# A change to a kernel

A Trainium2 kernel in raw Bass. Each change is traced through the code before it is run; then its result is given, and at the end why.

## The inputs

From the reference program:

~~~python
D_MODEL = 1024
BATCH = 1
SEQ = 256
DEPTH = 2
HEAD_DIM = 64
CONV_CH = 256
CONV_K = 31
SC_CH = 256
SC_K = 3
SWA_Q_HEADS = 4
SWA_KV_HEADS = 2
WINDOW = 128
BLOCK = 128
FOX_HEADS = 4
N_BUCKETS = 32
MAX_DISTANCE = 128
D_FF = 2816
N_BRANCH = 4
EPS = 1e-6
NEG_INF = -1e30
SWA_COLS = (SWA_Q_HEADS + 2 * SWA_KV_HEADS) * HEAD_DIM
FOX_COLS = 3 * FOX_HEADS * HEAD_DIM + FOX_HEADS
_SIZES = (CONV_CH, CONV_CH,
          SC_CH, SC_CH, SC_CH,
          SWA_Q_HEADS * HEAD_DIM, SWA_KV_HEADS * HEAD_DIM, SWA_KV_HEADS * HEAD_DIM,
          FOX_HEADS * HEAD_DIM, FOX_HEADS * HEAD_DIM, FOX_HEADS * HEAD_DIM, FOX_HEADS,
          N_BRANCH * D_MODEL)
SPLITS = tuple(int(s) for s in np.cumsum(_SIZES)[:-1])
IN_COLS = int(sum(_SIZES))
DEPTH_2 = 4
N_MIXERS = 3
MEM_LEN = 256
DA_HEADS = 8
DA_QK_DIM = 64
DA_V_DIM = 2 * DA_QK_DIM
Q_BLOCK = 128
REL_BUCKETS = 32
REL_MAX_DIST = 128
HG_EXPAND = 128
HG_HEADS = D_MODEL // HG_EXPAND
HG_V_DIM = D_MODEL // HG_HEADS
def setup_inputs(seed=0):
    out = dict(first_inputs(seed))
    for name, value in second_inputs(seed + 1).items():
        if name != "x":
            out[name + "_2"] = value
    return out
def setup_inputs(seed=0):
    import zlib
    import numpy as np
    out = dict(_drawn_inputs(seed))
    spreads = {}
    factors = {'conf_ln_b': 3.394,
     'swa_q_norm': 5.982,
     'swa_k_norm': 6.171,
     'swa_sink': 3.17,
     'fox_q_norm': 4.54,
     'fox_k_norm': 4.076,
     'norm_cross_2': 8.0,
     'norm_ffn_2': 3.164,
     'norm_mem_2': 8.0,
     'norm_final_2': 2.804,
     'da_lk1_2': 4.837,
     'da_lk2_2': 8.0,
     'da_subln_2': 4.53,
     'hg_lower_bounds_2': 6.729,
     'hg_onorm_2': 7.809,
     'sg_vnorm_2': 8.0}
    for name, (base, spread) in spreads.items():
        noise = np.random.default_rng([zlib.crc32(name.encode()), seed]).standard_normal(out[name].shape)
        drawn = base * np.exp(spread * noise) if base else spread * noise
        out[name] = __import__('jax').numpy.asarray(drawn.astype(out[name].dtype))
    for name, factor in factors.items():
        out[name] = (out[name] * factor).astype(out[name].dtype)
    return out
~~~

## The kernel

This version passes the check below. Parts that the changes do not touch are left out, as marked.

~~~python
import math
import numpy as np
import concourse.bass as bass
from concourse import mybir
F32 = mybir.dt.float32
F32R = mybir.dt.float32r
I32 = mybir.dt.int32
ALU = mybir.AluOpType
ACT = mybir.ActivationFunctionType
AX = mybir.AxisListType
P = 128
T = 256
TB = T // P
D = 1024
KD = D // P
DFF = 2816
FP = DFF // 256
UW = 2048
RING = 5
# ... lines 20 to 22 left out
CK, SK = 31, 3
NB = 32
PERIOD = 384
EPS = 1e-6
NEG = -1e30
# ... lines 28 to 34 left out
UNITS = L1 * (2 * 3 * FP + 34) + sum({"diff": 16, "hgrn": 20, "sgu": 12}[m] + 16 + 3 * FP for m in MIXERS)
# ... lines 36 to 53 left out
PCOL, NPAR = param_columns()
# ... lines 55 to 57 left out
def shape_constants():
# ... lines 59 to 82 left out
    for n, last in enumerate((128, 256)):
        row = np.where((dist >= 0) & (dist < last), bucket, NB)
        hot[row, n * PERIOD + np.arange(PERIOD)] = 1.0
    return c, hot
def build(nc, w_units, params_d, consts_d, hot_d, rel_d, x_d, mem_d, ws_d, bs_d, out_d,
          table_d, units=UNITS, stop_after=None):
# ... lines 89 to 95 left out
    raw = sb("raw", RING * UW)
    wl = sb("wl", RING * UW, F32R, offset=at[0] - 4 * RING * UW)
    wh = sb("wh", RING * UW, F32R)
    x = sb("x", KD * T)
    acts_at = at[0]
    ah = sb("ah", KD * T, F32R)
    al = sb("al", KD * T, F32R)
# ... lines 103 to 105 left out
    par = sb("par", NPAR)
# ... lines 107 to 117 left out
    def w(name, first, width, dt=F32):
# ... lines 119 to 124 left out
    sp = w("sp", 1088, 2 * (SK - 1 + T))
# ... lines 126 to 160 left out
    onehot = w("onehot", 10480, 2 * PERIOD)
    rel = w("rel", 11248, 16)
    trow = w("trow", 11264, 2 * PERIOD)
    def chunks(t, n=KD):
        return t[:, 0:n * T].rearrange("p (c t) -> p c t", c=n)
    def pcol(name, c=0, width=1, rows=P):
        first, size = PCOL[name]
        assert c + width <= size
        return par[0:rows, first + c:first + c + width]
    def ccol(name):
        first, size = CCOL[name]
        return con[:, first:first + size]
    ident = ccol("ident")
    G = [nc.alloc_psum_tensor(f"G{i}", [P, 512], F32) for i in range(4)]
    S = [nc.alloc_psum_tensor(f"S{i}", [P, 1024], F32) for i in range(2)]
    sem = {}
    def semaphore(name):
        sem[name] = nc.alloc_semaphore(name)
        return sem[name]
    raw_landed = [semaphore(f"raw_landed{i}") for i in range(RING)]
    high_ready = semaphore("high_ready")
# ... lines 182 to 187 stand in the diff
    memory_in = semaphore("memory_in")
    ones_ready = semaphore("ones_ready")
# ... lines 190 to 199 left out
    acts_ready = semaphore("acts_ready")
# ... lines 201 to 219 left out
    mixed_in = semaphore("mixed_in")
    vec_to_pe = semaphore("vec_to_pe")
    pe_to_vec = semaphore("pe_to_vec")
# ... lines 223 to 225 left out
    table_out = semaphore("table_out")
    bias_in = semaphore("bias_in")
    trow_ready = semaphore("trow_ready")
# ... lines 229 to 233 left out
    class Seen:
        def __init__(self):
            self.taken, self.given, self.last = {}, {}, None
        def next(self, s, k=1):
            self.taken[s.name] = self.taken.get(s.name, 0) + k
            return self.taken[s.name]
        def one(self, s):
            self.given[s.name] = self.given.get(s.name, 0) + 1
            self.last = s
            return 1
        def sofar(self, s):
            return self.given[s.name]
        def latest(self):
            return self.last, self.given[self.last.name]
# ... lines 248 to 262 left out
    def groups_cross():
        return [dict(nk=T, turn=range(4)) for g in range(2)]
# ... lines 265 to 278 stand in the diff
                    sp.wait_ge(unit_done, RING * i + (j + 1 - RING))
                    sp.dma_start(raw[:, j * UW:(j + 1) * UW], w_units[i * RING + j, :, :])\
                        .then_inc(raw_landed[j], 16)
            for c2 in range(KD // 2):
                sp.wait_ge(result, c2 + 1)
                sp.dma_start(out_d[:, 512 * c2:512 * (c2 + 1)], full[:, 512 * c2:512 * (c2 + 1)])\
                    .then_inc(stored, 16)
            sp.wait_ge(stored, 16 * (KD // 2))
        @block.gpsimd
        def _(pool):
            def low(n, j):
                pool.wait_ge(high_ready, n + 1)
# ... lines 291 to 297 stand in the diff
        def _(pe):
            c = Seen()
            unit = [0]
            gbank, sbank = [0], [0]
            expect = {}
            gfree, sfree = {}, {}
            def bank(ring, nxt, free, by, signals=1):
# ... lines 305 to 308 left out
                expect[by.name] = expect.get(by.name, 0) + signals
                free[k] = (by, expect[by.name])
                return ring[k % len(ring)]
            def g_bank(by):
                return bank(G, gbank, gfree, by)
            def s_bank(by, signals=1):
                return bank(S, sbank, sfree, by, signals)
            def g_bank_until(by, count):
                k = gbank[0]
                gbank[0] += 1
                if k - len(G) in gfree:
                    pe.wait_ge(*gfree[k - len(G)])
                gfree[k] = (by, count)
                return G[k % len(G)]
            def wcut(t, j, first, width):
                return t[:, j * UW + first:j * UW + first + width]
# ... lines 325 to 330 left out
            def features(out, j, xh, xl, fcs=2, col=256):
                for fc in range(fcs):
                    for k in range(KD):
                        parts = [(wcut(wh, j, k * 256 + fc * P, P), wcut(wl, j, k * 256 + fc * P, P),
# ... lines 335 to 344 stand in the diff
                        ins = product(out[:, fc * 256:fc * 256 + T], parts, k == 0 and fc == 0, k == KD - 1,
                                      skip_group_check=True)
                return ins
            def tokens_by_input(out, j, xh, xl, acts):
                for k in range(KD):
                    if k % 2 == 0:
                        pe.wait_ge(acts, c.next(acts))
                    for tb in range(TB):
                        a = k * T + tb * P
                        parts = [(xh[:, a:a + P], xl[:, a:a + P], wcut(wh, j, k * 256, 256), wcut(wl, j, k * 256, 256))]
# ... lines 355 to 357 left out
            def tokens(out, j, xh, xl, first=0, width=256, base=0):
                for tb in range(TB):
                    parts = [(xh[:, k * T + tb * P:k * T + tb * P + P], xl[:, k * T + tb * P:k * T + tb * P + P],
                              wcut(wh, j, k * 256 + first, width), wcut(wl, j, k * 256 + first, width))
# ... lines 362 to 364 left out
            def projection(count, by, xh, xl, acts=None, kind="features"):
                for u in range(count):
                    j = unit[0] % RING
                    out = g_bank(by)
                    pe.wait_ge(low_ready, unit[0] + 1)
                    first = acts if u == 0 else None
                    if kind == "features" and first is not None:
                        ins = features_by_input(out, j, xh, xl, first)
                    elif kind == "features":
                        ins = features(out, j, xh, xl)
                    elif first is not None:
                        ins = tokens_by_input(out, j, xh, xl, first)
                    else:
                        ins = tokens(out, j, xh, xl)
# ... lines 379 to 388 left out
            def keep_warm(n):
                k = gbank[0]
                if k - len(G) in gfree:
                    pe.wait_ge(*gfree[k - len(G)])
                for _ in range(n):
                    pe.matmul(G[k % len(G)][:, 0:P], ones[:, 0:P], ones[:, 0:P], start=True, stop=True)
# ... lines 395 to 411 left out
            def ffn(memory=False):
                n0 = unit[0]
                s0, v0 = expect.get("silu_ready", 0), c.taken.get("gated_ready", 0)
                g0 = gbank[0]
# ... lines 416 to 424 stand in the diff
                for u in range(2 * FP):
                    if u < 4:
                        free = gfree.get(g0 + u - 4)
                    else:
                        free = (silu_ready, s0 + u // 2 - 1) if u % 2 == 0 else (gated_ready, v0 + u // 2 - 1)
# ... lines 430 to 435 stand in the diff
                unit[0] += 2 * FP
                gbank[0] += 2 * FP
                expect["silu_ready"] = s0 + FP
                for k in range(4):
                    u = 2 * FP - 4 + k
# ... lines 441 to 446 stand in the diff
                    pe.wait_ge(gated_ready, u + (r0 + 1))
                    pe.wait_ge(low_ready, n + 1)
                    for kt in range(2):
                        for dc in range(KD):
                            out = y[dc // 4][:, (dc % 4) * T:(dc % 4 + 1) * T]
                            parts = [(wcut(wh, j, kt * D + dc * P, P), wcut(wl, j, kt * D + dc * P, P),
                                      gh[:, src + kt * T:src + kt * T + T],
                                      gl[:, src + kt * T:src + kt * T + T])]
                            ins = product(out, parts, first and kt == 0 and dc % 2 == 0,
                                          last and kt == 1, skip_group_check=True)
                    ins.then_inc(unit_done, 1)
                for u in range(FP - 2):
                    down((n1 + u) % RING, u, n1 + u, u * 512, u == 0, False)
                pe.wait_ge(gated_ready, r0 + FP)
                pe.wait_ge(low_ready, n1 + FP)
                for pair in range(KD // 2):
                    for u in (FP - 2, FP - 1):
                        j = (n1 + u) % RING
                        for dc in (2 * pair, 2 * pair + 1):
                            out = y[dc // 4][:, (dc % 4) * T:(dc % 4 + 1) * T]
                            parts = [(wcut(wh, j, kt * D + dc * P, P), wcut(wl, j, kt * D + dc * P, P),
# ... lines 468 to 503 left out
            def head_norm(src):
# ... lines 505 to 513 left out
                for half in range(2):
                    out = s_bank(copied)
                    for k in range(4):
                        hot = ident[0:KD, 4 * half + k:4 * half + k + 1].to_broadcast([KD, P])
                        ins = pe.matmul(out[:, k * T:(k + 1) * T], hot, root[0:KD, 0:T], start=True, stop=True)
                    ins.then_inc(pe_to_vec, 1)
# ... lines 520 to 528 left out
            def mix1(l):
                projection(1, copied, ah, al, acts_ready)
                projection(1, act_out, ah, al)
# ... lines 532 to 534 left out
                for k in range(KD):
                    ins = pe.matmul(out[0:4, 0:T], sp[:, 4 * k:4 * k + 4], x[:, k * T:(k + 1) * T],
                                    start=k == 0, stop=k == KD - 1)
                ins.then_inc(pe_to_vec, 1)
                projection(4, copied, ah, al)
                keys, both = g_bank(copied), g_bank(copied)
                pe.wait_ge(low_ready, unit[0] + 1)
                j = unit[0] % RING
                features(keys, j, ah, al, fcs=1)
                tokens(both, j, ah, al).then_inc(unit_done, 1)
# ... lines 545 to 547 left out
                def branch_part(k):
# ... lines 549 to 553 left out
                    pe.wait_ge(low_ready, unit[0] + 1)
                    j = unit[0] % RING
                    pe.wait_ge(acts_ready, c.next(acts_ready))
# ... lines 557 to 577 left out
                for first, last in ((0, 4), (4, 7)):
# ... lines 579 to 584 left out
                    ins.then_inc(pe_to_vec, 1)
# ... lines 586 to 629 left out
            def diff(i):
# ... lines 631 to 679 left out
                pe.matmul(out[:, 0:2], ones[0:HD, 0:P], small[0:HD, 16:18], start=True, stop=True)\
                    .then_inc(pe_to_vec, 1)
                projection(2, copied, ah, al)
                projection(2, copied, ah, al, kind="tokens")
                for p in range(4):
# ... lines 685 to 697 left out
                    if p < 2:
                        projection(1, copied, ah, al)
# ... lines 700 to 702 left out
                projection(4, x_ready, oh, ol, acts_ready)
            def hgrn(i):
                projection(2, copied, ah, al, acts_ready)
                row_sums()
                projection(2, copied, ah, al)
                projection(4, act_out, ah, al)
                projection(4, mem_copied, mh, ml)
                projection(4, copied, ah, al, kind="tokens")
                projection(4, act_out, ah, al)
# ... lines 712 to 717 left out
                ins.then_inc(pe_to_vec, 1)
                keep_warm(WARM["gating"])
                for _ in LEVELS:
                    pe.wait_ge(vec_to_pe, c.next(vec_to_pe))
                    for half in range(2):
# ... lines 723 to 727 left out
                        ins.then_inc(pe_to_vec, 1)
                    keep_warm(WARM["level"])
                pe.wait_ge(vec_to_pe, c.next(vec_to_pe))
                for half in range(2):
# ... lines 732 to 742 left out
                    ins.then_inc(pe_to_vec, 1)
                head_norm(he)
                projection(4, x_ready, hoh, hol, acts_ready)
            def sgu(i):
                projection(2, act_out, ah, al, acts_ready, kind="tokens")
                row_sums()
                projection(2, act_out, ah, al, kind="tokens")
                projection(4, act_out, ah, al)
                projection(2, mem_copied, mh, ml)
                pe.wait_ge(vec_to_pe, c.next(vec_to_pe))
                for n in range(2):
# ... lines 754 to 757 left out
                    ins.then_inc(pe_to_vec, 1)
                projection(2, mem_copied, mh, ml)
                projection(4, x_ready, soh, sol, acts_ready)
            def cross(i):
                projection(2, copied, ah, al, acts_ready)
                row_sums()
                projection(2, copied, ah, al)
# ... lines 765 to 786 left out
                cuts = c.taken[acts_ready.name]
                for half in range(2):
                    for g in range(2):
                        if half == 0:
                            pe.wait_ge(turned_in, c.next(turned_in, TB))
                        out = g_bank(mixed_in) if g == 0 else g_bank_until(acts_ready, cuts + 2 * half + 2)
                        for n in range(4):
                            f = 4 * half + n
                            ins = pv(out[:, n * P:(n + 1) * P],
                                     lambda b: vc[:, b * D + f * P:b * D + (f + 1) * P],
# ... lines 797 to 810 stand in the diff
                if kind != "ffn" and not consts[0]:
                    pe.wait_ge(consts_in, 16)
# ... lines 813 to 817 left out
        def _(act):
            c = Seen()
            unit = [0]
# ... lines 821 to 827 stand in the diff
            def s_next():
                sbank[0] += 1
                return S[(sbank[0] - 1) % len(S)]
            def high(n, j, turn):
                act.wait_ge(raw_landed[j], 16 * turn + 16)
                act.activation(wh[:, j * UW:(j + 1) * UW], raw[:, j * UW:(j + 1) * UW], ACT.Copy)\
                    .then_inc(high_ready, 1)
            def step(k=1):
                for _ in range(k):
# ... lines 837 to 839 left out
                    elif n < units:
                        high(n, n % RING, n // RING)
# ... lines 842 to 852 left out
            def first_high(n):
                act.wait_ge(raw_landed[n], 16)
                act.activation(wh[:, n * UW:(n + 1) * UW], raw[:, n * UW:(n + 1) * UW], ACT.Copy)\
                    .then_inc(high_ready, 1)
            def cut_input(gain):
                if inputs_read[0]:
                    act.wait_ge(unit_done, inputs_read[0])
                for k in range(KD // 2):
                    act.wait_ge(x_ready, c.next(x_ready))
                    for q in (2 * k, 2 * k + 1):
# ... lines 863 to 874 stand in the diff
                    act.activation(to, x[:, k * 512:(k + 1) * 512], ACT.Square)\
                        .then_inc(input_squared, c.one(input_squared))
                if not unit[0]:
                    for n in range(2, LEAD):
                        first_high(n)
                if unit[0] + LEAD < units:
                    high(unit[0] + LEAD, (unit[0] + LEAD) % RING, (unit[0] + LEAD) // RING)
# ... lines 882 to 901 left out
            def cut(dst=ah, pairs=range(KD // 2), src=full):
                for k in pairs:
                    act.wait_ge(full_ready, c.next(full_ready))
                    act.activation(dst[:, k * 512:(k + 1) * 512], src[:, k * 512:(k + 1) * 512],
                                          ACT.Copy).then_inc(acts_high, c.one(acts_high))
# ... lines 907 to 917 left out
            def passed(count):
                step(count)
                gbank[0] += count
            def copy_memory(n, u, values=False):
                act.wait_ge(unit_done, n + 1)
                bank = g_next()
                if values:
                    to = vc[:, :].rearrange("p (b n) -> p b n", b=2)[:, :, u * 256:(u + 1) * 256]
                    ins = act.activation(to, bank[:, :].rearrange("p (b n) -> p b n", b=2), ACT.Copy)
                else:
                    ins = act.activation(kc[:, u * 512:(u + 1) * 512], bank[:, :], ACT.Copy)
# ... lines 929 to 932 left out
            def out_units():
                owed[0] = KD // 2
                gbank[0] += KD // 2
            def ffn(gain, memory=False):
                cut_input(gain)
                if memory:
                    act.dma_start(memx[:, :], mem_d).then_inc(memory_in, 16)
# ... lines 940 to 947 stand in the diff
                    if u:
                        high(n + LEAD, (n0 + u + LEAD) % RING, turn_a)
                    act.wait_ge(scaled, p + (m0 + 1))
                    if wait:
                        act.wait_ge(gated, p + (v0 - 1))
                    s = (u // 2) % 2
# ... lines 954 to 959 stand in the diff
                    if memory and u == 8:
                        act.wait_ge(memory_in, 16)
# ... lines 962 to 971 left out
                gbank[0] += 2 * FP
                c.next(gated, FP)
                c.next(scaled, FP)
                sbank[0] += 2
# ... lines 976 to 978 left out
            def exps(groups, sink=None, scale=1.0):
                def exp(g):
# ... lines 981 to 990 left out
                        ins = act.activation(small[:, half + 12:half + 16], small[:, half + 12:half + 16],
                                             ACT.Exp)
# ... lines 993 to 999 stand in the diff
                    act.dma_start(to[:, h * T:(h + 1) * T], rows[:, 0:T]).then_inc(bias_in, 16)
            def mix1(l):
# ... lines 1002 to 1006 left out
                short = S[sbank[0] % len(S)][:, 512:1024]
# ... lines 1008 to 1017 left out
                act.activation(bh[:, 512:1024], short, ACT.Copy).then_inc(acts_high, c.one(acts_high))
# ... lines 1019 to 1022 left out
                gbank[0] += 1
# ... lines 1024 to 1030 left out
                def branch_part(k):
                    step()
                    if PARTS[k % 5] == "out":
                        sbank[0] += 2
# ... lines 1035 to 1039 left out
                def cut_gated(u):
                    act.wait_ge(full_ready, c.next(full_ready))
                    act.activation(bh[:, u * 512:(u + 1) * 512], gates[12 + u][:, :], ACT.Copy)\
# ... lines 1043 to 1045 left out
                sbank[0] += 1
# ... lines 1047 to 1051 left out
                sbank[0] += 2
                branch_part(4)
                shaped = S[sbank[0] % len(S)][:, 512:1024]
# ... lines 1055 to 1061 left out
                act.activation(bh[:, 0:512], shaped, ACT.Copy).then_inc(acts_high, c.one(acts_high))
# ... lines 1063 to 1069 left out
                for g, spec in enumerate(groups_mix1()):
# ... lines 1071 to 1073 left out
                    gbank[0] += spec["nk"] // P + 1
# ... lines 1075 to 1142 left out
            def cross(i):
# ... lines 1144 to 1153 left out
                gbank[0] += 2 * TB
                oh3 = chunks(oh)
                for half in range(2):
                    for g in range(2):
                        bank = g_next()
                        act.wait_ge(heads_out, c.next(heads_out))
                        act.activation(oh3[:, 4 * half:4 * half + 4, g * P:(g + 1) * P],
                                       bank[:, :].rearrange("p (c t) -> p c t", c=4), ACT.Copy)\
                            .then_inc(acts_high, c.one(acts_high))
                out_units()
            def hgrn(i):
# ... lines 1165 to 1190 left out
                sbank[0] += 1
# ... lines 1192 to 1197 left out
                sbank[0] += 2 * len(LEVELS) + 2
# ... lines 1199 to 1203 left out
                sbank[0] += 2
# ... lines 1205 to 1207 left out
            def sgu(i):
                cut_input(f"norm_mix{i}")
                act.dma_start(swt[:, :], ws_d).then_inc(bias_in, 16)
                act.dma_start(sbs[:, :], bs_d.to_broadcast([P, 1024])).then_inc(bias_in, 16)
# ... lines 1212 to 1233 left out
                sbank[0] += 2
                step(2)
                inputs_read[0] = unit[0]
                cut(soh)
# ... lines 1238 to 1261 stand in the diff
            def s_next():
                sbank[0] += 1
                return S[(sbank[0] - 1) % len(S)]
            def step(k=1):
                unit[0] += k
            def bc(ap, n):
                return ap.unsqueeze(2).to_broadcast([ap.shape[0], ap.shape[1], n])
            flag = small[:, 92:93]
            def low(k, src, dsth, dstl):
                dve.wait_ge(acts_high, c.next(acts_high))
                dve.tensor_tensor(dstl[:, k * 512:(k + 1) * 512], src[:, k * 512:(k + 1) * 512],
                                     dsth[:, k * 512:(k + 1) * 512].bitcast(F32), ALU.subtract)\
                    .then_inc(acts_ready, c.one(acts_ready))
# ... lines 1275 to 1293 left out
            def norm(src, gain, dsth=ah, dstl=al, dst=full):
                reciprocal_root(1.0 / D)
                for k in range(KD // 2):
# ... lines 1297 to 1301 left out
                        ins.then_inc(s, c.one(s))
                    dve.wait_ge(*c.latest())
# ... lines 1304 to 1309 stand in the diff
                    for q in (2 * k, 2 * k + 1):
                        ins = dve.scalar_tensor_tensor(al[:, q * T:(q + 1) * T], x[:, q * T:(q + 1) * T],
                                                       pcol(gain, q), ah[:, q * T:(q + 1) * T].bitcast(F32),
                                                       ALU.mult, ALU.subtract)
                    ins.then_inc(acts_ready, c.one(acts_ready))
                for k in range(KD // 2):
# ... lines 1316 to 1322 stand in the diff
                    dve.wait_ge(input_squared, c.next(input_squared))
                    last = k == KD // 2 - 1
                    s = added if last else vec_step
                    dve.tensor_tensor(full[:, 0:512] if last else total, total, full[:, k * 512:(k + 1) * 512],
# ... lines 1327 to 1344 left out
            along = rr[:, 0:T].unsqueeze(1).to_broadcast([P, 2, T])
            def per_token(n):
                return rr[:, T:T + TB].unsqueeze(2).to_broadcast([P, TB, n])
# ... lines 1348 to 1353 left out
            def lows(src=full, dsth=ah, dstl=al):
                for k in range(KD // 2):
                    low(k, src, dsth, dstl)
# ... lines 1357 to 1368 left out
            def passed(count):
                step(count)
                gbank[0] += count
            def residual_units():
                def one(u):
                    step()
                    dve.wait_ge(unit_done, unit[0])
                    xs = x[:, u * 512:(u + 1) * 512]
                    dve.tensor_tensor(xs, g_next()[:, :], xs, ALU.add).then_inc(x_ready, c.one(x_ready))
                update[0] = one
            def first_input(k):
                dve.wait_ge(x_in[k], 16)
# ... lines 1381 to 1402 left out
            def ffn(gain, factor, memory=False):
                r0, s0, v0 = (c.given.get("gated_ready", 0), c.taken.get("silu_ready", 0),
# ... lines 1405 to 1415 stand in the diff
                    s = (u // 2) % 2
                    sg = full[:, s * 512:(s + 1) * 512]
                    gate, value = G[(g0 + u - 1) % 4][:, :], G[(g0 + u) % 4][:, :]
# ... lines 1419 to 1427 left out
                    dve.tensor_copy(to_h, value).then_inc(gated_high, 1)
                    dve.wait_ge(gated_high, p + (h0 + 1))
# ... lines 1430 to 1435 stand in the diff
                        lows(memn, mh, ml)
                for s, k in ((gated_ready, r0), (gated, v0), (gated_high, h0), (scaled, m0), (up_scaled, w0)):
# ... lines 1438 to 1440 left out
                gbank[0] += 2 * FP
                y, done = [s_next(), s_next()], unit[0]
                def one(k):
                    if k < KD // 2 - 1:
                        dve.wait_ge(columns_done, c.next(columns_done))
                    else:
                        dve.wait_ge(unit_done, done)
                    xs = x[:, k * 512:(k + 1) * 512]
                    dve.scalar_tensor_tensor(xs, y[k // 2][:, (k % 2) * 512:(k % 2 + 1) * 512], factor, xs,
                                                ALU.mult, ALU.add).then_inc(x_ready, c.one(x_ready))
# ... lines 1451 to 1524 left out
            def mix1(l):
                cut_input(f"mix_norm{l}")
                dve.tensor_tensor(sp[:, 0:4 * KD].rearrange("p (k h) -> p k h", h=4),
# ... lines 1528 to 1543 left out
                dve.wait_ge(pe_to_vec, c.next(pe_to_vec))
# ... lines 1545 to 1587 left out
                def low_of(src, u):
                    dve.wait_ge(acts_high, c.next(acts_high))
                    dve.tensor_tensor(bl[:, u * 512:(u + 1) * 512], src,
                                      bh[:, u * 512:(u + 1) * 512].bitcast(F32), ALU.subtract)\
                        .then_inc(acts_ready, c.one(acts_ready))
# ... lines 1593 to 1645 left out
                def low_gated(u):
                    low_of(gates[12 + u], u)
                    dve.wait_ge(acts_ready, c.sofar(acts_ready))
# ... lines 1649 to 1651 left out
                dve.wait_ge(pe_to_vec, c.next(pe_to_vec))
# ... lines 1653 to 1655 left out
                for k in range(2):
                    a = acc[:, k * T:(k + 1) * T]
                    s = copied if k else vec_step
                    dve.tensor_tensor(a, a, mean, ALU.subtract).then_inc(s, c.one(s))
# ... lines 1660 to 1667 left out
                for first, last in ((0, 4), (4, 7)):
                    dve.wait_ge(pe_to_vec, c.next(pe_to_vec))
# ... lines 1670 to 1713 left out
                def between(g):
                    for k in range(*BETWEEN[g]):
                        if k == 6:
                            low_of(shaped, 0)
                            dve.wait_ge(acts_ready, c.sofar(acts_ready))
# ... lines 1719 to 1757 left out
            def diff(i):
# ... lines 1759 to 1794 left out
                dve.wait_ge(pe_to_vec, c.next(pe_to_vec))
# ... lines 1796 to 1799 left out
                dve.scalar_tensor_tensor(small[:, 80:81], lam[:, 1:2], -init, small[:, 18:19],
                                         ALU.add, ALU.subtract).then_inc(copied, c.one(copied))
# ... lines 1802 to 1835 left out
                def cut_heads(p):
                    bank = g_next()
                    dve.wait_ge(acts_high, c.next(acts_high))
                    dve.scalar_tensor_tensor(ol[:, p * 512:(p + 1) * 512], bank[:, :], small[:, 81:82],
                                             oh[:, p * 512:(p + 1) * 512].bitcast(F32), ALU.mult, ALU.subtract)\
                        .then_inc(acts_ready, c.one(acts_ready))
# ... lines 1842 to 1887 left out
            def head_norm(chunk, dsth, dstl):
                head_roots(KD, P)
                for half in range(2):
                    dve.wait_ge(pe_to_vec, c.next(pe_to_vec))
# ... lines 1892 to 1898 left out
            def cross(i):
# ... lines 1900 to 1914 left out
                for half in range(2):
                    for g in range(2):
                        b3 = g_next()[:, :].rearrange("p (c t) -> p c t", c=4)
                        dve.wait_ge(acts_high, c.next(acts_high))
                        pieces = ((0, 4, mixed_in),) if g == 0 else ((0, 2, acts_ready), (2, 4, acts_ready))
# ... lines 1920 to 1926 left out
            def hgrn(i):
# ... lines 1928 to 1950 left out
                dve.tensor_tensor(lb, lb, e4[:, :, 0], ALU.subtract).then_inc(vec_step, c.one(vec_step))
# ... lines 1952 to 2032 left out
                dve.wait_ge(pe_to_vec, c.next(pe_to_vec))
# ... lines 2034 to 2037 left out
                for k, lv in enumerate(LEVELS):
# ... lines 2039 to 2046 left out
                    for half in range(2):
                        dve.wait_ge(pe_to_vec, c.next(pe_to_vec))
                        mask = masks[:, k * P:(k + 1) * P].unsqueeze(1).to_broadcast([P, 8, P])
# ... lines 2050 to 2054 left out
                for half in range(2):
                    dve.wait_ge(pe_to_vec, c.next(pe_to_vec))
# ... lines 2057 to 2068 left out
            def sgu(i):
# ... lines 2070 to 2075 left out
                dve.tensor_tensor(w3, w3, ccol("tril").unsqueeze(1).to_broadcast([P, 8, P]), ALU.mult)\
# ... lines 2077 to 2089 left out
                for n in range(2):
                    dve.wait_ge(pe_to_vec, c.next(pe_to_vec))
# ... lines 2092 to 2121 left out
            dve.wait_ge(ones_ready, c.sofar(ones_ready))
            dve.wait_ge(par_in, 16)
            consts = [False]
# ... lines 2125 to 2131 stand in the diff
                 "cross": lambda: cross(l)}[kind]()
            for k in range(KD // 2):
# ... lines 2134 to 2140 left out
def column_unit(a):
    return a.reshape(KD, P, 256).transpose(1, 0, 2).reshape(P, UW)
def row_unit(a):
    return a.reshape(2, P, D).transpose(1, 0, 2).reshape(P, UW)
# ... lines 2145 to 2183 left out
def parameters(v):
    out = np.zeros((P, NPAR), np.float32)
    def put(name, a):
        first, width = PCOL[name]
# ... lines 2188 to 2217 left out
def layout(v):
    consts, hot = shape_constants()
    rel = np.full((NB + 1, 12), NEG, np.float32)
    rel[0:NB, 0:4] = v["rel_bias"]
    rel[0:NB, 4:12] = v["rel_bias_2"].T
    ws = v["sg_w_s_2"][0].transpose(2, 0, 1).reshape(P, 8 * P)
    arrays = {"w_units": weight_units(v), "params": parameters(v), "consts": consts, "hot": hot,
              "rel": rel, "x_in": feature_major(v["x"][0]), "mem_in": feature_major(v["mem_2"][0]),
# ... lines 2226 to 2241 left out
~~~

## The check

Each version is built for the chip and then run in the instruction-level simulator with its race detector on. The run must end, and the outputs must be finite and agree with the reference within bounds. A version can fail by a data race, a semaphore race, a deadlock, NaN or inf, wrong values, a read of memory that it has not written, or a refusal by the build. The simulator fills memory that was never written with NaN and refuses most reads of bytes that still belong to an earlier tile.

## Change 1, to the kernel above

~~~diff
--- before.py
+++ after.py
@@ -182,6 +182,10 @@
     low_ready = semaphore("low_ready")
     unit_done = semaphore("unit_done")
     x_in = [semaphore(f"x_in{k}") for k in range(KD // 2)]
+    first_landed = [semaphore(f"first_landed_{k}") for k in range(KD // 2 - 1)]
+    par_rest = semaphore("par_rest")
+    first_high_ready = semaphore("first_high_ready")
+    first_low_ready = semaphore("first_low_ready")
     par_in = semaphore("par_in")
     tables_in = semaphore("tables_in")
     consts_in = semaphore("consts_in")
@@ -265,14 +269,18 @@
     with nc.Block() as block:
         @block.sync
         def _(sp):
-            sp.dma_start(par[:, :], params_d).then_inc(par_in, 16)
+            sp.dma_start(par[:, 0:KD], params_d[:, 0:KD]).then_inc(par_in, 16)
             for k in range(KD // 2):
-                sp.dma_start(x[:, k * 512:(k + 1) * 512], x_d[:, k * 512:(k + 1) * 512]).then_inc(x_in[k], 16)
-            sp.dma_start(raw[:, 0:UW], w_units[0, :, :]).then_inc(raw_landed[0], 16)
-            sp.dma_start(onehot[0:NB + 1, :], hot_d).then_inc(tables_in, 16)
-            sp.dma_start(rel[0:NB + 1, 0:12], rel_d).then_inc(tables_in, 16)
+                cols = slice(k * 512, (k + 1) * 512)
+                sp.dma_start(x[:, cols], x_d[:, cols]).then_inc(x_in[k], 16)
+                sp.dma_start(raw[:, cols], w_units[0, :, cols])\
+                    .then_inc(raw_landed[0] if k == KD // 2 - 1 else first_landed[k], 16)
             for n in range(1, RING):
                 sp.dma_start(raw[:, n * UW:(n + 1) * UW], w_units[n, :, :]).then_inc(raw_landed[n], 16)
+                if n == 1:
+                    sp.dma_start(onehot[0:NB + 1, :], hot_d).then_inc(tables_in, 16)
+                    sp.dma_start(rel[0:NB + 1, 0:12], rel_d).then_inc(tables_in, 16)
+            sp.dma_start(par[:, KD:NPAR], params_d[:, KD:NPAR]).then_inc(par_rest, 16)
             sp.dma_start(con[:, :], consts_d).then_inc(consts_in, 16)
             with sp.Fori(1, units // RING) as i:
                 for j in range(RING):
@@ -291,7 +299,10 @@
                 pool.tensor_tensor(wl[:, j * UW:(j + 1) * UW], raw[:, j * UW:(j + 1) * UW],
                                    wh[:, j * UW:(j + 1) * UW].bitcast(F32), ALU.subtract)\
                     .then_inc(low_ready, 1)
-            with pool.Fori(0, units // RING) as i:
+            pool.wait_ge(low_ready, 2)
+            for j in range(2, RING):
+                low(j, j)
+            with pool.Fori(1, units // RING) as i:
                 for j in range(RING):
                     low(RING * i + j, j)
         @block.tensor
@@ -335,10 +346,12 @@
                                   xh[:, k * T:(k + 1) * T], xl[:, k * T:(k + 1) * T])]
                         ins = product(out[:, fc * col:fc * col + T], parts, k == 0, k == KD - 1)
                 return ins
-            def features_by_input(out, j, xh, xl, acts):
+            def features_by_input(out, j, xh, xl, acts, pieces=False):
                 for k in range(KD):
                     if k % 2 == 0:
                         pe.wait_ge(acts, c.next(acts))
+                    if k % 2 == 0 and pieces:
+                        pe.wait_ge(*((low_ready, 1) if k == KD - 2 else (first_low_ready, k // 2 + 1)))
                     for fc in range(2):
                         parts = [(wcut(wh, j, k * 256 + fc * P, P), wcut(wl, j, k * 256 + fc * P, P),
                                   xh[:, k * T:(k + 1) * T], xl[:, k * T:(k + 1) * T])]
@@ -416,9 +429,10 @@
                 def unit_of(j, u, n, free):
                     if free is not None:
                         pe.wait_ge(*free)
-                    pe.wait_ge(low_ready, n + 1)
+                    if n:
+                        pe.wait_ge(low_ready, n + 1)
                     if u == 0:
-                        ins = features_by_input(G[g0 % 4], n0 % RING, ah, al, acts_ready)
+                        ins = features_by_input(G[g0 % 4], n0 % RING, ah, al, acts_ready, pieces=n == 0)
                     else:
                         ins = features(G[(g0 + j) % 4], (n0 + j) % RING, ah, al)
                     ins.then_inc(unit_done, 1)
@@ -430,6 +444,8 @@
                     unit_of(u, u, n0 + u, free)
                     if u == 1:
                         row_sums()
+                    if n0 == 0 and u == 2:
+                        bias_tables()
                     if memory and u == 13:
                         norm_sums(memn)
                         c.next(acts_ready, KD // 2)
@@ -441,6 +457,8 @@
                     gfree[gbank[0] - 4 + k] = ((silu_ready, s0 + u // 2 + 1) if u % 2 == 0
                                                else (gated_ready, v0 + u // 2 + 1))
                 n1 = unit[0]
+                if not n0:
+                    pe.wait_ge(trow_ready, 2)
                 y = [s_bank(x_ready, 2), s_bank(x_ready, 2)]
                 r0 = c.taken.get("gated_ready", 0)
                 def down(j, u, n, src, first, last):
@@ -797,14 +815,13 @@
                                      pt2[:, g * 1024:(g + 1) * 1024], f // 2, T)
                         ins.then_inc(heads_out, 1)
                 projection(4, x_ready, oh, ol, acts_ready)
-            pe.wait_ge(tables_in, 2 * 16)
-            for n in range(2):
-                ins = pe.matmul(G[n][0:12, 0:PERIOD], rel[0:NB + 1, 0:12],
-                                onehot[0:NB + 1, n * PERIOD:(n + 1) * PERIOD], start=True, stop=True)
-            ins.then_inc(pe_to_vec, 1)
-            gbank[0] = 2
+            def bias_tables():
+                pe.wait_ge(tables_in, 2 * 16)
+                for n in range(2):
+                    ins = pe.matmul(S[1][0:12, n * 512:n * 512 + PERIOD], rel[0:NB + 1, 0:12],
+                                    onehot[0:NB + 1, n * PERIOD:(n + 1) * PERIOD], start=True, stop=True)
+                ins.then_inc(pe_to_vec, 1)
             expect[x_ready.name] = KD // 2
-            gfree[0] = gfree[1] = (trow_ready, 2)
             pe.wait_ge(ones_ready, 3)
             consts = [False]
             for kind, blk, l, which in stages:
@@ -821,7 +838,7 @@
             early = [0]
             inputs_read = [0]
             owed = [0]
-            gbank, sbank = [2], [0]
+            gbank, sbank = [0], [0]
             def g_next():
                 gbank[0] += 1
                 return G[(gbank[0] - 1) % len(G)]
@@ -863,12 +880,17 @@
                         ins = act.activation(ah[:, q * T:(q + 1) * T], x[:, q * T:(q + 1) * T], ACT.Copy,
                                              scale=pcol(gain, q))
                     ins.then_inc(acts_high, c.one(acts_high))
+                    if not unit[0]:
+                        cols = slice(k * 512, (k + 1) * 512)
+                        last = k == KD // 2 - 1
+                        act.wait_ge(*((raw_landed[0], 16) if last else (first_landed[k], 16)))
+                        act.activation(wh[:, cols], raw[:, cols], ACT.Copy)\
+                            .then_inc(high_ready if last else first_high_ready, 1)
                     if owed[0] and owed[0] >= KD // 2 - k:
                         owed[0] -= 1
                         step()
                 first_sum = S[sbank[0] % len(S)]
                 if not unit[0]:
-                    first_high(0)
                     first_high(1)
                 for k in range(KD // 2):
                     to = full[:, k * 512:(k + 1) * 512] if k else first_sum[:, 512:1024]
@@ -940,8 +962,6 @@
                 n0, v0, m0 = unit[0], c.taken.get("gated", 0), c.taken.get("scaled", 0)
                 input_root()
                 warm(ACT.Silu)
-                if not n0:
-                    send_tables()
                 early[0] = 0
                 g0 = gbank[0]
                 def pair(u, p, n, turn_a, turn_b, wait):
@@ -954,6 +974,8 @@
                     act.activation(full[:, s * 512:(s + 1) * 512], G[(g0 + u) % 4][:, :], ACT.Silu)\
                         .then_inc(silu_ready, 1)
                     high(n + LEAD + 1, (n0 + u + LEAD + 1) % RING, turn_b)
+                    if not n0:
+                        send_tables(p)
                 for u in range(0, 2 * FP, 2):
                     n = n0 + u
                     pair(u, u // 2, n, (n + LEAD) // RING, (n + LEAD + 1) // RING, u >= 4)
@@ -993,7 +1015,7 @@
                     ins.then_inc(exp_ready, c.one(exp_ready))
                 return exp
             def load_bias(to, heads, first):
-                act.wait_ge(table_out, 2 * 16)
+                act.wait_ge(table_out, 12 * 16)
                 for h in range(heads):
                     rows = table_d[first + h, :, :].rearrange("a b -> (a b)")
                     rows = rows[P - 1:P - 1 + P * (PERIOD - 1)].rearrange("(q n) -> q n", q=P)
@@ -1238,24 +1260,27 @@
                 copy_memory(unit[0] - 2, 2)
                 copy_memory(unit[0] - 1, 3)
                 out_units()
-            def send_tables():
-                act.wait_ge(trow_ready, 2)
-                for n, heads, first in ((0, 4, 0), (1, 8, 4)):
-                    act.dma_start(table_d[first:first + heads, :, :],
-                                  trow[first:first + heads, n * PERIOD:(n + 1) * PERIOD]
-                                  .unsqueeze(1).to_broadcast([heads, P, PERIOD])).then_inc(table_out, 16)
+            def send_tables(p):
+                if p == 1:
+                    act.wait_ge(trow_ready, 2)
+                heads = {9: (8, 9), 10: (10, 11)}.get(p, (p - 1,)) if p else ()
+                for head in heads:
+                    n = 0 if head < 4 else 1
+                    act.dma_start(table_d[head:head + 1, :, :],
+                                  trow[head:head + 1, n * PERIOD:(n + 1) * PERIOD]
+                                  .unsqueeze(1).to_broadcast([1, P, PERIOD])).then_inc(table_out, 16)
             act.wait_ge(ones_ready, 3)
             act.wait_ge(par_in, 16)
             for kind, blk, l, which in stages:
                 {"ffn": lambda: ffn(ffn_params(blk, l, which)[0], before_memory(blk, l, which)), "mix1": lambda: mix1(l), "diff": lambda: diff(l),
                  "hgrn": lambda: hgrn(l), "sgu": lambda: sgu(l), "cross": lambda: cross(l)}[kind]()
             norm(x, None)
-            act.wait_ge(table_out, 2 * 16)
+            act.wait_ge(table_out, 12 * 16)
         @block.vector
         def _(dve):
             c = Seen()
             unit = [0]
-            gbank, sbank = [2], [0]
+            gbank, sbank = [0], [0]
             def g_next():
                 gbank[0] += 1
                 return G[(gbank[0] - 1) % len(G)]
@@ -1304,6 +1329,12 @@
                     if k:
                         low(k - 1, dst, dsth, dstl)
                 low(KD // 2 - 1, dst, dsth, dstl)
+            def first_low(k):
+                cols = slice(k * 512, (k + 1) * 512)
+                last = k == KD // 2 - 1
+                dve.wait_ge(*((high_ready, 1) if last else (first_high_ready, k + 1)))
+                dve.tensor_tensor(wl[:, cols], raw[:, cols], wh[:, cols].bitcast(F32), ALU.subtract)\
+                    .then_inc(low_ready if last else first_low_ready, 1)
             def cut_input(gain):
                 def low_part(k):
                     dve.wait_ge(acts_high, c.next(acts_high))
@@ -1316,7 +1347,14 @@
                     update[0](k)
                     if k:
                         low_part(k - 1)
+                        if not unit[0]:
+                            first_low(k - 1)
                 low_part(KD // 2 - 1)
+                if not unit[0]:
+                    first_low(KD // 2 - 1)
+                    dve.wait_ge(high_ready, 2)
+                    dve.tensor_tensor(wl[:, UW:2 * UW], raw[:, UW:2 * UW], wh[:, UW:2 * UW].bitcast(F32),
+                                      ALU.subtract).then_inc(low_ready, 1)
                 total = S[sbank[0] % len(S)][:, 512:1024]
                 dve.wait_ge(input_squared, c.next(input_squared))
                 for k in range(1, KD // 2):
@@ -1405,11 +1443,6 @@
                               c.given.get("gated", 0))
                 h0, m0, w0 = (c.given.get(s, 0) for s in ("gated_high", "scaled", "up_scaled"))
                 cut_input(gain)
-                if not unit[0]:
-                    dve.wait_ge(pe_to_vec, c.next(pe_to_vec))
-                    for n in range(2):
-                        dve.tensor_copy(trow[0:12, n * PERIOD:(n + 1) * PERIOD], G[n][0:12, 0:PERIOD])\
-                            .then_inc(trow_ready, c.one(trow_ready))
                 input_root()
                 n0, g0 = unit[0], gbank[0]
                 def pair(u, p, n, at_p):
@@ -1430,6 +1463,11 @@
                     dve.tensor_tensor(to_l, value, to_h.bitcast(F32), ALU.subtract).then_inc(gated_ready, 1)
                 for p in range(FP):
                     pair(2 * p + 1, p, n0 + 2 * p + 1, 512 * p)
+                    if not n0 and p == 0:
+                        dve.wait_ge(pe_to_vec, c.next(pe_to_vec))
+                        for n in range(2):
+                            dve.tensor_copy(trow[0:12, n * PERIOD:(n + 1) * PERIOD], S[1][0:12, n * 512:n * 512 + PERIOD])\
+                                .then_inc(trow_ready, c.one(trow_ready))
                     if memory and p == 7:
                         scale_memory()
                     if memory and p == 9:
@@ -2125,7 +2163,8 @@
             for kind, blk, l, which in stages:
                 if kind != "ffn" and not consts[0]:
                     dve.wait_ge(consts_in, 16)
-                    dve.wait_ge(table_out, 2 * 16)
+                    dve.wait_ge(table_out, 12 * 16)
+                    dve.wait_ge(par_rest, 16)
                     consts[0] = True
                 {"ffn": lambda: ffn(*ffn_params(blk, l, which), before_memory(blk, l, which)), "mix1": lambda: mix1(l),
                  "diff": lambda: diff(l), "hgrn": lambda: hgrn(l), "sgu": lambda: sgu(l),
~~~

### Trace

**Step 1, the hunks.**
- Semaphores: `first_landed` (3), `par_rest`, `first_high_ready`, `first_low_ready` are added.
- Sync queue: `par` is split at column KD=8; unit 0 comes in four 512-column pieces; tables load after unit 1; `par_rest` signals the remainder.
- Pool: waits `low_ready` 2, then lows 2..4, then the loop from 1.
- PE `features_by_input`: `pieces` adds waits per two k.
- PE ffn: unit 0 skips its `low_ready` wait; `bias_tables()` at u == 2; `trow_ready` wait before `y`.
- PE start: table matmuls move from G[0], G[1] to `S[1]`; the bank start of 2 goes.
- ACT: `gbank` starts at 0; `wh` pieces in `cut_input`; `first_high(0)` removed; `send_tables(p)` per pair; counts 2*16 become 12*16.
- DVE: `gbank` 0; `first_low`; low of unit 1; `trow` copies move after pair 0; `par_rest` waited.

**Step 2, the pieces of unit 0.** Do DMA pieces, highs, lows and matmuls name the same bytes? `cols` is k*512..(k+1)*512, so pieces cover 0-511, 512-1023, 1024-1535, 1536-2047. The matmul cuts `k * 256 + fc * P`, 128 wide, so input chunks 0 and 1 lie in piece 0, and 6 and 7 in piece 3. PE waits at k=0, 2, 4 are `first_low_ready` 1, 2, 3; at k=6 `low_ready` 1. DVE signals `first_low_ready` for k=0, 1, 2 and `low_ready` for k=3. Each landing has its own semaphore (`first_landed[0..2]`, `raw_landed[0]`), so no 16-count is filled by another DMA, the hazard that the Trainium skill's DMA page warns of. ACT waits for each of the four before it reads that piece.

**Step 3, aliasing of `wl` and `raw`.** `offset=at[0] - 4 * RING * UW` puts `wl` on `raw`. Can DVE overwrite a piece that ACT still reads? `first_low(k)` waits `first_high_ready` k+1, or `high_ready` 1 for the last, attached to the ACT instruction that reads that piece. Output and first input are exactly the same bytes, so the split read of a two-port mode is not a concern; `tensor_tensor` has none. Both SBUF inputs start at partition 0, so the quadrant hang does not arise. The next DMA over slot 0 waits `unit_done` 1, after PE has read it. These orders hold.

**Step 4, does the start loop of ACT and DVE stall?** ACT trip k needs `x_ready` k+1. DVE trip 0 gives 1; trip 1 gives 2, then needs `acts_high` 1 and `first_high_ready` 1, both from ACT trip 0. Trip 3 gives `x_ready` 4 after `first_low(1)`, which needs ACT trip 1. After its `update[0](3)` come `first_low(2)` and `first_low(3)`; ACT trip 3 needs only `x_ready` 4 and a landing. Then DVE waits `high_ready` 2: `first_high(1)` follows directly on ACT, before the squares. ACT's squares need nothing from that DVE low. No cycle.

**Step 5, `low_ready` from two engines.** Can PE's wait be met by the wrong increment? DVE gives 1 (unit 0), then 2 (unit 1), on a FIFO engine. Pool executes `pool.wait_ge(low_ready, 2)` before `low(2, 2)`, so 3 can only be unit 2. Pool's static lows use n=j=2, 3, 4, and the loop's first is n=5, j=0; last is unchanged. `high_ready` likewise is 1 (last piece), 2 (`first_high(1)`), then 3 onward. `if n:` omits the wait only for n=0, where step 2's waits stand. Unit 1 waits 2.

**Step 6, the parameter split.** Who reads `par[:, 8:]` before `par_rest`? DVE waits it at the first non-ffn stage. ACT has no such wait, and reads `scale=pcol(gain, q)` in mix1's `cut_input`. That read follows `act.wait_ge(x_ready, ...)`, counts 5..8. These are issued by `one(k)`, which DVE calls as `update[0](k)` inside its own mix1 `cut_input`, after `dve.wait_ge(par_rest, 16)`. So ACT is ordered through `x_ready`. PE's use of parameter products such as `sp` comes through DVE writes in the same stage. Inside the first ffn the gain must occupy columns 0..7; `param_columns` is left out, as are the operands of `input_root`, so this part is unproved here.

**Step 7, the table matmuls in `S[1]`.** Each S tensor is 1024 fp32, two banks; n*512 puts 384 columns in each bank, with no crossing, and both use `start=True`. Who else is on S[1]? At `sbank` 0 the squares and the running total use `S[0][:, 512:1024]`. `row_sums` takes its bank in left-out lines; the first is S[0] by the ring if it takes one. The later owner is `y`, and `pe.wait_ge(trow_ready, 2)` precedes both `s_bank` calls. DVE reads S[1] only after `pe_to_vec`, whose increment rides on the second matmul; matmuls complete in program order, so the first is covered. The stale accumulate bits are cleared by the down products' starts on dc even, one per bank.

**Step 8, count of `pe_to_vec`.** The table increment now comes after `row_sums` rather than before. If `row_sums` signals DVE on this semaphore, `input_root` consumes it before pair 0, in the same order; if it signals another, nothing shifts. Those lines are left out, but both arrangements agree.

**Step 9, work area.** `onehot` is 10480..11247, `rel` 11248..11263, `trow` 11264..12031. The gated tiles need FP*512 = 5632 columns each; their placement is left out, but two back to back end at exactly 11264. Then the low tile first touches `onehot` in pair 9 (5632+4608=10240..10751). Is this after the matmul read? DVE waits `pe_to_vec` directly after pair 0, so pairs 1..10 all follow. `tables_in` 32 makes the DMA precede the matmul. `trow` lies past the pair writes.

**Step 10, wait cycle around the tables.** PE does units 0, 1, sums, 2, then the tables. DVE pair 0 needs unit 1 and SiLU 0, then `pe_to_vec`. Unit 2 needs `low_ready` 3, from `high_ready` 3, which ACT issues within `cut_input` if LEAD exceeds 2, or by the following `high`. Nothing in u=2 depends on DVE's post-pair point, because banks 0..3 have no `gfree` entry below 0. ACT waits `trow_ready` 2 at the end of pair 1, which DVE reaches without pair 1. Progress continues.

**Step 11, `send_tables`.** p=0 gives none; p=1..8 heads 0..7; p=9 heads 8, 9; p=10 heads 10, 11. That is 12 DMAs, 192 = 12*16, matching all three waits. Heads 0..3 use n=0, others n=1, as before. Source and destination are [1, 128, 384]; the source's repeated dim has step 0 and the partition comes from dim 0, which is legal. Only full totals are awaited. `trow` reuse in mix1 follows DVE's 12*16 wait, and ACT follows through `x_ready`.

**Step 12, G ring.** PE, ACT and DVE now all start at 0; PE's `gbank[0] = 2` and the two `gfree` entries went together. Old protection of G[0], G[1] is unneeded since the tables left them. `c.one(trow_ready)` changes `latest()`, but the printed use follows a fresh `c.one`.

**Step 13, weighing.** No printed line yields a fault. The riskiest new access is ACT's gain read from `par[:, 8:]` in mix1 without its own wait, closed by DVE's `par_rest` wait ahead of `x_ready`. The residual doubt is the unseen column order and the bank of `row_sums`. The forecast is that the version passes.

Verdict before the run: it passes the check (chance of passing: 84 in 100).

### Result

The version passed the check. It also gave the right result on a Trainium2 chip.

## Why change 1 passed

A near version failed with a semaphore race:

~~~text
SemaphoreRace: Activation (I-24920) waits for semaphore $112 first_landed >= 16, which can be met by SP (I-116) (incremented it to 16) and also by SP (I-120) (incremented it to 48): on hardware the wait may pass after either.
~~~

From that version to this one:

~~~diff
--- before.py
+++ after.py
@@ -183,5 +183,6 @@
     unit_done = semaphore("unit_done")
     x_in = [semaphore(f"x_in{k}") for k in range(KD // 2)]
-    first_landed = semaphore("first_landed")
+    first_landed = [semaphore(f"first_landed_{k}") for k in range(KD // 2 - 1)]
+    par_rest = semaphore("par_rest")
     first_high_ready = semaphore("first_high_ready")
     first_low_ready = semaphore("first_low_ready")
@@ -274,5 +275,5 @@
                 sp.dma_start(x[:, cols], x_d[:, cols]).then_inc(x_in[k], 16)
                 sp.dma_start(raw[:, cols], w_units[0, :, cols])\
-                    .then_inc(raw_landed[0] if k == KD // 2 - 1 else first_landed, 16)
+                    .then_inc(raw_landed[0] if k == KD // 2 - 1 else first_landed[k], 16)
             for n in range(1, RING):
                 sp.dma_start(raw[:, n * UW:(n + 1) * UW], w_units[n, :, :]).then_inc(raw_landed[n], 16)
@@ -280,5 +281,5 @@
                     sp.dma_start(onehot[0:NB + 1, :], hot_d).then_inc(tables_in, 16)
                     sp.dma_start(rel[0:NB + 1, 0:12], rel_d).then_inc(tables_in, 16)
-            sp.dma_start(par[:, KD:NPAR], params_d[:, KD:NPAR]).then_inc(par_in, 16)
+            sp.dma_start(par[:, KD:NPAR], params_d[:, KD:NPAR]).then_inc(par_rest, 16)
             sp.dma_start(con[:, :], consts_d).then_inc(consts_in, 16)
             with sp.Fori(1, units // RING) as i:
@@ -883,5 +884,5 @@
                         cols = slice(k * 512, (k + 1) * 512)
                         last = k == KD // 2 - 1
-                        act.wait_ge(*((raw_landed[0], 16) if last else (first_landed, 16 * (k + 1))))
+                        act.wait_ge(*((raw_landed[0], 16) if last else (first_landed[k], 16)))
                         act.activation(wh[:, cols], raw[:, cols], ACT.Copy)\
                             .then_inc(high_ready if last else first_high_ready, 1)
@@ -1263,5 +1264,5 @@
                 if p == 1:
                     act.wait_ge(trow_ready, 2)
-                heads = {10: (10, 11)}.get(p, (p - 1,)) if p else ()
+                heads = {9: (8, 9), 10: (10, 11)}.get(p, (p - 1,)) if p else ()
                 for head in heads:
                     n = 0 if head < 4 else 1
@@ -2164,5 +2165,5 @@
                     dve.wait_ge(consts_in, 16)
                     dve.wait_ge(table_out, 12 * 16)
-                    dve.wait_ge(par_in, 2 * 16)
+                    dve.wait_ge(par_rest, 16)
                     consts[0] = True
                 {"ffn": lambda: ffn(*ffn_params(blk, l, which), before_memory(blk, l, which)), "mix1": lambda: mix1(l),
~~~

The easiest place to break is unit 0, which now lands in four DMAs on the sync queue while ACT converts each piece as it arrives. `.then_inc(raw_landed[0] if k == KD // 2 - 1 else first_landed[k], 16)` gives every piece its own semaphore, and `act.wait_ge(*((raw_landed[0], 16) if last else (first_landed[k], 16)))` waits for the full 16 of that piece alone.

The near version put the first three pieces on one `first_landed` and waited for `16 * (k + 1)`. Its run reports that ACT's wait for 16 can be met by I-116 (to 16) and also by I-120 (to 48). Those totals match the first and third of three increments of 16, so I-120 is likely piece 2.

The diff also mends two things that this message does not name. The second `par` load shared `par_in` with the first, which is the same kind of sharing. The near version's `send_tables` left out head 9, so it issued 11 DMAs (176) against waits for `12 * 16` = 192.

The rule stands in both the message and the Trainium skill's DMA page. A DMA's semaphore counts up to 16 engines that finish independently, completion is not FIFO per issuing engine, and in-flight DMAs sharing a semaphore can fill each other's count. ACT could then read a piece of `raw` before it had landed.

Downstream, `first_high_ready` and `first_low_ready` may count upward on one semaphore, because their increments ride on ACT and DVE instructions of strict FIFO engines.

The trace in hindsight. The forecast was right. Step 2 decided it: it gives each landing its own semaphore, "so no 16-count is filled by another DMA", which is exactly the near version's failure. Step 5 closes the companion risk, `low_ready` incremented by both DVE and Pool, with `pool.wait_ge(low_ready, 2)`. Step 11's recount of the 12 table DMAs covers the missing head 9 of the near version.

Step 13 ranks the later `par` columns as riskiest; the near run points first to the piece landings.

Steps 6, 7, 8, 9 and 10 rest partly on left-out lines: the column order of `par`, the bank and signal of `row_sums`, the placement of the gated tiles, and LEAD. The pass in the simulator, and the right result on the chip, show that none of these broke the run; they do not reveal the unseen lines.

To carry over. When one load is split into several DMAs whose pieces are consumed as they land, check that each in-flight piece has its own semaphore and a wait for its full 16. A rising threshold on a semaphore shared by pieces in flight together does not identify which piece landed, even when one queue issues them all.
